# A change to a kernel

A Trainium2 kernel in Tile for eight cores. Each change is traced through the code before it is run; then its result is given, and at the end why.

## The inputs

From the reference program:

~~~python
D_MODEL = 2048
BATCH = 1
SEQ = 512
DEPTH = 2
N_EVEN = (DEPTH + 1) // 2
N_ODD = DEPTH // 2
W_A = D_MODEL // 2
W_B = D_MODEL // 2
HEAD_DIM = 64
CONV_A = 3
CONV_B = 31
W_C = D_MODEL
POOL_WINDOWS = (2, 4, 8, 16)
N_POOL_GROUPS = len(POOL_WINDOWS)
G_C = W_C // N_POOL_GROUPS
EVEN_IN = 4 * W_A + 3 * W_B
ODD_IN = 2 * W_C
EPS = 1e-6
kernel_name = "hybrid_shortconv_conformer_pool_sandwich"
_drawn_inputs = setup_float32
def setup_float32(seed: int = 0) -> dict:
    key = jax.random.key(0)
    ks = jax.random.split(key, 24)
    f32 = jnp.float32
    def nrm(k, shape, scale):
        return jax.random.normal(k, shape, f32) * scale
    def gain(k, shape):
        return 1.0 + 0.05 * jax.random.normal(k, shape, f32)
    return {
        "x": jax.random.normal(ks[0], (BATCH, SEQ, D_MODEL), f32),
        "e_norm_pre": gain(ks[1], (N_EVEN, D_MODEL)),
        "e_norm_post": gain(ks[2], (N_EVEN, D_MODEL)),
        "e_w_in": nrm(ks[3], (N_EVEN, D_MODEL, EVEN_IN), D_MODEL ** -0.5),
        "e_a_conv": nrm(ks[4], (N_EVEN, CONV_A, W_A), CONV_A ** -0.5),
        "e_b_conv": nrm(ks[5], (N_EVEN, CONV_B, W_B), CONV_B ** -0.5),
        "e_b_conv_bias": nrm(ks[6], (N_EVEN, W_B), 0.02),
        "e_b_ln_g": gain(ks[7], (N_EVEN, W_B)),
        "e_b_ln_b": nrm(ks[8], (N_EVEN, W_B), 0.02),
        "e_w_out": nrm(ks[9], (N_EVEN, W_A + W_B, D_MODEL), (W_A + W_B) ** -0.5),
        "o_norm_pre": gain(ks[10], (N_ODD, D_MODEL)),
        "o_norm_post": gain(ks[11], (N_ODD, D_MODEL)),
        "o_w_in": nrm(ks[12], (N_ODD, D_MODEL, ODD_IN), D_MODEL ** -0.5),
        "o_c_w": nrm(ks[13], (N_ODD, N_POOL_GROUPS, G_C, G_C), G_C ** -0.5),
        "o_c_b": nrm(ks[14], (N_ODD, N_POOL_GROUPS, G_C), 0.02),
        "o_c_scale": gain(ks[15], (N_ODD, W_C)),
        "o_w_out": nrm(ks[16], (N_ODD, W_C, D_MODEL), W_C ** -0.5),
    }
def setup_float32(seed=0):
    import zlib
    import numpy as np
    out = dict(_drawn_inputs(seed))
    spreads = {}
    factors = {'e_b_conv_bias': 3.101, 'e_b_ln_b': 6.75}
    for name, (base, spread) in spreads.items():
        noise = np.random.default_rng([zlib.crc32(name.encode()), seed]).standard_normal(out[name].shape)
        drawn = base * np.exp(spread * noise) if base else spread * noise
        out[name] = __import__('jax').numpy.asarray(drawn.astype(out[name].dtype))
    for name, factor in factors.items():
        out[name] = (out[name] * factor).astype(out[name].dtype)
    return out
def setup_inputs():
    return {k: jnp.asarray(v).astype(jnp.bfloat16) for k, v in setup_float32(0).items()}
~~~

## The kernel

This version passes the check below.

~~~python
import contextlib
import ml_dtypes
import numpy as np
from concourse import mybir
import concourse.bass as bass
from concourse.libnrt import PhysicalAddress
from concourse.replica_groups import get_dma_mask_from_physical, logical_to_physical_core_id
AF = mybir.ActivationFunctionType
ALU = mybir.AluOpType
AX = mybir.AxisListType
ALL = ("core_a", "core_b", "hbm")
EPS = 1e-6
D = 2048
WB = 1024
def input_shard_spec():
    return {
        "e_norm_post": (None, ALL),
        "e_a_conv": (None, None, ALL),
        "e_b_conv": (None, None, ALL),
        "e_b_conv_bias": (None, ALL),
        "e_b_ln_g": (None, ALL),
        "e_b_ln_b": (None, ALL),
        "e_w_out": (None, None, ALL),
        "o_norm_pre": (None, ALL),
        "o_norm_post": (None, ALL),
        "o_c_w": (None, ("core_a", "core_b"), None, "hbm"),
        "o_c_b": (None, ("core_a", "core_b"), "hbm"),
        "o_c_scale": (None, ALL),
        "o_w_out": (None, None, ALL),
    }
def pool_bands():
    i, o = np.arange(128)[:, None], np.arange(128)[None, :]
    out = np.zeros((4, 128, 3, 128), np.float32)
    for g in range(4):
        w = 2 << g
        inside = ((i <= o) & (o - i < w)).astype(np.float32)
        out[g, :, 0] = inside / w - (i == o)
        out[g, :, 1] = (o - (i - 128) < w).astype(np.float32) / w
        out[g, :, 2] = inside / np.minimum(o + 1, w) - (i == o)
    return out.astype(ml_dtypes.bfloat16)
def tap_masks():
    k = np.arange(32)[:, None]
    shift, step = k % 4 == np.arange(4)[None, :], k // 4 == np.arange(8)[None, :]
    return np.concatenate([shift, step], 1).astype(ml_dtypes.bfloat16)
def kernel(tc, ins, outs):
    nc = tc.nc
    bf = mybir.dt.bfloat16
    f32 = mybir.dt.float32
    i32 = mybir.dt.int32
    x, out = ins["x"], outs[0]
    PSUM = bass.MemoryType.PSUM
    ET = mybir.EngineType
    SYNC = mybir.DependencyInfo(mybir.DependencyClass.Sync, mybir.DependencyReason.DATA)
    def after(inst, other):
        tc.add_manual_dep(inst.ins, other.ins.name, SYNC, reason="pace")
    with (
        tc.tile_pool(name="sb", bufs=1) as P,
        tc.tile_pool(name="wk", bufs=2) as W,
        tc.tile_pool(name="pacc", bufs=4, space=PSUM) as PA,
        tc.tile_pool(name="ptr", bufs=2, space=PSUM) as PT,
        tc.tile_pool(name="pms", bufs=2, space=PSUM) as PM,
    ):
        xt = P.tile([128, 4, 256], bf, name="xt")
        hT = [P.tile([128, 8, 4, 64], bf, name=f"hT{i}") for i in range(4)]
        w0 = [P.tile([128, 16, 128], bf, name=f"w0_{b}") for b in range(7)]
        wo0 = P.tile([128, 16, 256], bf, name="wo0")
        w1 = [P.tile([128, 16, 256], bf, name=f"w1_{b}") for b in range(2)]
        cw = P.tile([128, 4, 256], bf, name="cw")
        wo1 = P.tile([128, 16, 256], bf, name="wo1")
        xo = P.tile([128, 4, 256], bf, name="xo")
        gp0 = P.tile([128, 256], bf, name="gp0")
        gp1 = P.tile([128, 256], bf, name="gp1")
        g0r = P.tile([16, 128], bf, name="g0r")
        prm = P.tile([16, 128], bf, name="prm")
        wr = P.tile([32, 128], bf, name="wr")
        tapm = P.tile([32, 12], bf, name="tapm")
        uA = [P.tile([128, 8, 256], bf, name=f"uA{h}") for h in range(2)]
        uB = [P.tile([128, 8, 256], bf, name=f"uB{h}") for h in range(2)]
        h1 = [P.tile([128, 8, 2, 128], bf, name=f"h1_{q}") for q in range(4)]
        pp = [P.tile([128, 2, 128], bf, name=f"pp{q}") for q in range(4)]
        band = P.tile([128, 3, 128], bf, name="band")
        u1 = [hT[q].rearrange("p r k t -> p (r k t)") for q in range(4)]
        u1 = [t.rearrange("p (r c t) -> p r c t", r=8, c=2) for t in u1]
        orx = [P.tile([128, 8, 256], bf, name=f"orx{q}") for q in range(4)]
        lnr = [P.tile([128, 8, 4], f32, name=f"lnr{h}") for h in range(2)]
        ysr = [P.tile([128, 8, 4], f32, name=f"ysr{q}") for q in range(4)]
        zsr = [P.tile([128, 8, 1], f32, name=f"zsr{q}") for q in range(4)]
        warm = P.tile([128, 1], f32, name="warm")
        nc.vector.memset(warm[:], 0.0)
        nc.vector.memset(wr[:], 0.0)
        nc.vector.memset(prm[:], 0.0)
        dma = nc.sync.dma_start
        nc.scalar.dma_start(out=g0r[:], in_=ins["e_norm_pre"][0].rearrange("(k p) -> k p", p=128))
        nc.scalar.dma_start(out=wr[0:31], in_=ins["e_b_conv"][0])
        pid = nc.partition_id()
        nc.scalar.activation(warm[:], warm[:], AF.Silu)
        xv = x[0].rearrange("(t p) d -> p t d", p=128)
        wv = ins["e_w_in"][0].rearrange("(k p) (b n) -> p k b n", p=128, b=7)
        AX_, AB_, AC_, AZ_, BV_, BG_, BZ_ = range(7)
        xr = x[0].rearrange("(h t) (k j c) -> h j t k c", h=2, j=2, k=4)
        for h in range(2):
            dma(out=xt[64 * h : 64 * h + 64], in_=xr[h][:, bass.ds(pid * 32, 32)])
        def load_w0(b, k0, k1):
            return dma(out=w0[b][:, k0:k1], in_=wv[:, k0:k1, b, bass.ds(pid * 128, 128)])
        load_w0(BG_, 0, 8)
        load_w0(BG_, 8, 16)
        load_w0(BV_, 0, 4)
        gated = [load_w0(BV_, k, k + 4) for k in (4, 8, 12)]
        paced = gated[1:]
        for b in (AX_, AC_, BZ_, AZ_, AB_):
            if b in (AX_, AC_):
                paced.append(load_w0(b, 0, 8))
                paced.append(load_w0(b, 8, 16))
            else:
                paced.append(load_w0(b, 0, 16))
        paced.append(dma(out=xo[:], in_=xv[:, :, bass.ds(pid * 256, 256)]))
        wo0v = ins["e_w_out"][0].rearrange("(k p) n -> p k n", p=128)
        w1v = ins["o_w_in"][0].rearrange("(k p) (b n) -> p k b n", p=128, b=2)
        wo1v = ins["o_w_out"][0].rearrange("(k p) n -> p k n", p=128)
        for k0 in (8, 0):
            paced.append(dma(out=wo0[:, k0 : k0 + 8], in_=wo0v[:, k0 : k0 + 8]))
        for b in range(2):
            for k0 in (0, 8):
                paced.append(
                    dma(out=w1[b][:, k0 : k0 + 8], in_=w1v[:, k0 : k0 + 8, b, bass.ds(pid * 256, 256)])
                )
        cwv = ins["o_c_w"][0, 0].rearrange("(j k p) n -> p j k n", p=128, j=2)
        for j in range(2):
            paced.append(dma(out=cw[:, 2 * j : 2 * j + 2], in_=cwv[:, bass.ds((pid + j) % 2, 1)]))
        bands = nc.inline_tensor(pool_bands(), name="pool_bands")
        paced.append(dma(out=band[:], in_=bands[bass.ds(pid // 2, 1)]))
        for k0 in (0, 8):
            paced.append(dma(out=wo1[:, k0 : k0 + 8], in_=wo1v[:, k0 : k0 + 8]))
        for i in range(2, len(paced)):
            after(paced[i], paced[i - 2])
        last_loads = paced[-2:]
        ident = P.tile([128, 128], bf, name="ident")
        ones = P.tile([128, 256], bf, name="ones")
        mhalf = P.tile([128, 2], f32, name="mhalf")
        nc.vector.memset(ones[:], 1.0)
        nc.vector.memset(mhalf[:], -0.5)
        nc.gpsimd.affine_select(
            out=ident[:], in_=ones[:, 0:128], pattern=[[-1, 128]], compare_op=ALU.is_equal,
            fill=0.0, base=0, channel_multiplier=1,
        )
        def pw(dst, src):
            nc.gpsimd.tensor_tensor(out=dst, in0=src, in1=mhalf[0 : src.shape[0], 0 : src.shape[1]], op=ALU.pow)
        g0c = P.tile([128, 16], f32, name="g0c")
        xg = P.tile([128, 4, 4, 64], bf, name="xg")
        hx = [P.tile([128, 4, 64], bf, name=f"hx{i}") for i in range(4)]
        pair = P.tile([128, 64], f32, name="pair")
        for h in range(2):
            nc.vector.tensor_tensor(
                out=pair[:, 32 * h : 32 * h + 32], in0=ident[:, 64 * h : 64 * h + 32],
                in1=ident[:, 64 * h + 32 : 64 * h + 64], op=ALU.add,
            )
        def xnorm():
            pp = PM.tile([128, 512], f32, name="pm")
            nc.tensor.matmul(pp[:, 0:16], lhsT=g0r[:], rhs=ident[0:16, 0:16], start=True, stop=True)
            nc.vector.tensor_copy(g0c[:], pp[:, 0:16])
            ss = P.tile([128, 2], f32, name="ss")
            junk = [P.tile([128, 2, 256], bf, name=f"junk{i}") for i in range(2)]
            nc.scalar.activation(junk[0][:], xt[:, 0:2], AF.Square, scale=D ** -0.5, accum_out=ss[:, 0:1])
            nc.vector.tensor_tensor_reduce(
                out=junk[1][:], in0=xt[:, 2:4], in1=xt[:, 2:4], op0=ALU.mult, op1=ALU.add,
                scale=1.0 / D, scalar=0.0, accum_out=ss[:, 1:2],
            )
            ps = [PT.tile([128, 8, 64], f32, name="pT").rearrange("p a b -> p (a b)") for _ in range(2)]
            def tp(i):
                for kk in range(2):
                    nc.tensor.matmul(
                        ps[i // 2][:, (2 * (i % 2) + kk) * 128 :][:, 0:128], lhsT=xt[:, i, kk * 128 : kk * 128 + 128],
                        rhs=ident[:], start=True, stop=True,
                    )
            tp(0)
            tp(1)
            nc.tensor.matmul(pp[0:64, 16:18], lhsT=pair[:], rhs=ss[:], start=True, stop=True)
            tp(2)
            tp(3)
            ms = P.tile([64, 1], f32, name="ms")
            nc.vector.tensor_scalar(
                out=ms[:], in0=pp[0:64, 16:17], scalar1=pp[0:64, 17:18], scalar2=EPS, op0=ALU.add, op1=ALU.add
            )
            r = P.tile([64, 1], f32, name="r0")
            pw(r[:], ms[:])
            dr = P.tile([64, 64], bf, name="dr")
            def gain(i):
                nc.vector.tensor_tensor(
                    out=xg[:, i].rearrange("p (j k) (h t) -> p k h j t", j=2, h=2),
                    in0=ps[i // 2][:, (i % 2) * 256 : (i % 2) * 256 + 256].rearrange("p (k h j t) -> p k h j t", k=2, h=2, j=2),
                    in1=g0c[:, 4 * i : 4 * i + 4].rearrange("p (j k) -> p k j", j=2).unsqueeze(2).unsqueeze(4).to_broadcast([128, 2, 2, 2, 32]),
                    op=ALU.mult,
                )
            def scale(i):
                last = nc.vector.tensor_tensor(
                    out=hx[i][:], in0=xg[:, i], in1=pp[:, 64:128].unsqueeze(1).to_broadcast([128, 4, 64]), op=ALU.mult
                )
                bcast(
                    hT[i].rearrange("p r k t -> p r (k t)"), hx[i].rearrange("p k t -> p (k t)"),
                    "R p f -> S p R f", hT[i][:],
                )
                if i:
                    after(gated[i - 1], last)
            gain(0)
            nc.vector.tensor_scalar(out=dr[:], in0=ident[0:64, 0:64], scalar1=r[:, 0:1], scalar2=None, op0=ALU.mult)
            nc.tensor.matmul(pp[:, 64:128], lhsT=ones[0:64, 0:128], rhs=dr[:], start=True, stop=True)
            gain(1)
            scale(0)
            scale(1)
            gain(2)
            scale(2)
            gain(3)
            scale(3)
        def warmup():
            wp = PA.tile([128, 512], f32, name="acc")
            for i in range(18):
                nc.tensor.matmul(wp[:, 0:256], lhsT=ident[:], rhs=ones[:], start=True, stop=True)
        rows, todo = {}, []
        def param_loads():
            nrow = 0
            load = nc.gpsimd.dma_start
            load(out=tapm[:], in_=nc.inline_tensor(tap_masks(), name="tap_masks")[:, :])
            for name, ap in (
                ("bbias", ins["e_b_conv_bias"][:, :]),
                ("aconv", ins["e_a_conv"][0]),
                ("lng", ins["e_b_ln_g"][:, :]),
                ("lnb", ins["e_b_ln_b"][:, :]),
                ("g1", ins["o_norm_pre"][0].rearrange("(k p) -> k p", p=128)),
                ("cb", ins["o_c_b"][0, 0].rearrange("(k p) -> k p", p=128)),
                ("cs", ins["o_c_scale"][0].rearrange("(k p) -> k p", p=128)),
            ):
                n = ap.shape[0]
                rows[name] = nrow
                todo.append((prm[nrow : nrow + n, :], ap))
                nrow += n
            for dst, ap in todo[:3]:
                load(out=dst, in_=ap)
        def late_param_loads():
            for dst, ap in todo[3:]:
                nc.gpsimd.dma_start(out=dst, in_=ap)
            nc.gpsimd.dma_start(out=gp0[:], in_=ins["e_norm_post"][0].partition_broadcast(128))
            nc.gpsimd.dma_start(out=gp1[:], in_=ins["o_norm_post"][0].partition_broadcast(128))
        pc = P.tile([128, 16], f32, name="pc")
        wcol = P.tile([128, 32], bf, name="wcol")
        sel = P.tile([128, 32], bf, name="sel")
        wst = P.tile([128, 32, 32], bf, name="wst")
        dgA = P.tile([128, 3, 128], bf, name="dgA")
        wm = P.tile([32, 4, 4, 32], bf, name="wm")
        def tap_rows():
            for c in range(4):
                nc.vector.tensor_tensor(
                    out=wm[:, c], in0=wr[:, 32 * c : 32 * c + 32].unsqueeze(1).to_broadcast([32, 4, 32]),
                    in1=tapm[:, 0:4].unsqueeze(2).to_broadcast([32, 4, 32]), op=ALU.mult,
                )
            for s in range(4):
                nc.vector.tensor_scalar(
                    out=sel[32 * s : 32 * s + 32], in0=ident[32 * s : 32 * s + 32, 32 * s : 32 * s + 32],
                    scalar1=0.5, scalar2=None, op0=ALU.mult,
                )
        def params():
            pp = PM.tile([128, 512], f32, name="pm")
            for c in range(4):
                nc.tensor.matmul(
                    pp[:, 8 * c : 8 * c + 8], lhsT=wm[:, c].rearrange("k s m -> k (s m)"), rhs=tapm[:, 4:12],
                    start=True, stop=True,
                )
            nc.tensor.matmul(pp[:, 32:48], lhsT=prm[:], rhs=ident[0:16, 0:16], start=True, stop=True)
            nc.vector.tensor_copy(wcol[:], pp[:, 0:32])
            nc.vector.tensor_copy(pc[:], pp[:, 32:48])
            nc.vector.tensor_tensor(
                out=wst[:], in0=sel[:].unsqueeze(1).to_broadcast([128, 32, 32]),
                in1=wcol[:].unsqueeze(2).to_broadcast([128, 32, 32]), op=ALU.mult,
            )
            for j in range(3):
                nc.vector.tensor_scalar(
                    out=dgA[:, j], in0=ident[:], scalar1=col("aconv", j), scalar2=None, op0=ALU.mult
                )
        def col(name, i=0):
            c = rows[name] + i
            return pc[:, c : c + 1]
        yst = [P.tile([128, 4], f32, name=f"yst{q}") for q in range(4)]
        def xstat():
            for q in range(4):
                jk = W.tile([128, 256], bf, name="jk")
                nc.scalar.activation(jk[:], xo[:, q], AF.Square, scale=D ** -0.5, accum_out=yst[q][:, 3:4])
        glu = P.tile([128, 30 + 512], bf, name="glu")
        acx = P.tile([128, 2 + 512], bf, name="acx")
        nc.vector.memset(glu[:, 0:30], 0.0)
        nc.vector.memset(acx[:, 0:2], 0.0)
        im = [P.tile([128, 4, 284], bf, name=f"im{h}") for h in range(2)]
        for t in im:
            nc.vector.memset(t[96:128, :, 280:284], 0.0)
        def im2col(h):
            for c in range(4):
                eng = nc.gpsimd if c == 3 else nc.vector
                for s in range(4):
                    n = 284 if s < 3 else 283
                    eng.tensor_copy(
                        im[h][32 * s : 32 * s + 32, c, 0:n],
                        glu[32 * c : 32 * c + 32, 256 * h + s : 256 * h + s + n],
                    )
        ths = {}
        def gat(h, pg):
            ths[h] = P.tile([128, 256], bf, name=f"th{h}")
            nc.scalar.activation(ths[h][:], pg[:, 0:256], AF.Tanh, scale=0.5)
        def val(h, pv):
            nc.vector.scalar_tensor_tensor(
                out=glu[:, 30 + 256 * h : 286 + 256 * h], in0=ths[h][:], scalar=1.0, in1=pv[:, 0:256],
                op0=ALU.add, op1=ALU.mult,
            )
        cbt = [P.tile([128, 256], bf, name=f"cb{h}") for h in range(2)]
        def convB(h):
            ps = PA.tile([128, 512], f32, name="acc")
            for j in range(8):
                for c in range(4):
                    nc.tensor.matmul(
                        ps[32 * c : 32 * c + 32, 0:256], lhsT=wst[:, 8 * c + j], rhs=im[h][:, c, 4 * j : 4 * j + 256],
                        start=(j == 0), stop=(j == 7), tile_position=(0, 32 * c),
                    )
            sq = P.tile([128, 256], bf, name="sq", bufs=2)
            nc.scalar.activation(cbt[h][:], ps[:, 0:256], AF.Identity, bias=col("bbias"))
            nc.scalar.activation(sq[:], ps[:, 0:256], AF.Square, bias=col("bbias"))
            return sq
        def lnstat(h, sq):
            pst = PM.tile([128, 512], f32, name="pm")
            for tt in range(2):
                sl = slice(tt * 128, tt * 128 + 128)
                nc.tensor.matmul(pst[:, tt : tt + 1], lhsT=cbt[h][:, sl], rhs=ones[:, 0:1], start=True, stop=True)
                nc.tensor.matmul(pst[:, 2 + tt : 3 + tt], lhsT=sq[:, sl], rhs=ones[:, 0:1], start=True, stop=True)
            st = P.tile([128, 4], f32, name=f"lst{h}")
            nc.vector.tensor_copy(st[:], pst[:, 0:4])
            bcast(lnr[h][:], st[:], "R p f -> S p R f", lnr[h][:])
        def sum8(dst, src):
            nc.vector.tensor_reduce(out=dst, in_=src.rearrange("p r f -> p f r"), axis=AX.X, op=ALU.add)
        def lnscal(h):
            sm = W.tile([128, 4], f32, name="lsm")
            sum8(sm[:], lnr[h][:])
            mu = W.tile([128, 2], f32, name="lmu")
            nc.vector.tensor_scalar(out=mu[:], in0=sm[:, 0:2], scalar1=1.0 / WB, scalar2=None, op0=ALU.mult)
            ex = W.tile([128, 2], f32, name="lex")
            nc.vector.tensor_scalar(
                out=ex[:], in0=sm[:, 2:4], scalar1=1.0 / WB, scalar2=EPS, op0=ALU.mult, op1=ALU.add
            )
            m2 = W.tile([128, 2], f32, name="lm2")
            nc.vector.tensor_tensor(out=m2[:], in0=mu[:], in1=mu[:], op=ALU.mult)
            var = W.tile([128, 2], f32, name="lvar")
            nc.vector.tensor_tensor(out=var[:], in0=ex[:], in1=m2[:], op=ALU.subtract)
            nc.vector.tensor_scalar(out=var[:], in0=var[:], scalar1=EPS, scalar2=None, op0=ALU.max)
            a = W.tile([128, 2], f32, name="la")
            pw(a[:], var[:])
            b = W.tile([128, 2], f32, name="lb")
            nc.vector.scalar_tensor_tensor(
                out=b[:], in0=mu[:], scalar=-1.0, in1=a[:], op0=ALU.mult, op1=ALU.mult
            )
            dg = P.tile([128, 2, 2, 128], bf, name="ldg", bufs=2)
            for tt in range(2):
                for i, s in enumerate((a, b)):
                    nc.vector.tensor_scalar(
                        out=dg[:, i, tt], in0=ident[:], scalar1=s[:, tt : tt + 1], scalar2=None, op0=ALU.mult
                    )
            return dg
        def lnapply(h, dg, sbz):
            pb = PM.tile([128, 512], f32, name="pm")
            for i in range(2):
                nc.tensor.matmul(
                    pb[:, i * 256 : i * 256 + 256], lhsT=ones[:, 0:128], rhs=dg[:, i].rearrange("p t f -> p (t f)"),
                    start=True, stop=True,
                )
            t1 = P.tile([128, 256], f32, name="lt1", bufs=2)
            nc.vector.tensor_tensor(out=t1[:], in0=cbt[h][:], in1=pb[:, 0:256], op=ALU.mult)
            nc.vector.tensor_tensor(out=t1[:], in0=t1[:], in1=pb[:, 256:512], op=ALU.add)
            sy = P.tile([128, 256], bf, name="lsy", bufs=2)
            nc.scalar.activation(sy[:], t1[:], AF.Silu, scale=col("lng"), bias=col("lnb"))
            ub = P.tile([128, 256], bf, name=f"ub{h}")
            nc.vector.tensor_tensor(out=ub[:], in0=sy[:], in1=sbz[:], op=ALU.mult)
            bcast(uB[h][:], ub[:], "R p f -> S p R f", uB[h][:])
        def mm0(h, b, ks=range(16), ps=None):
            if ps is None:
                ps = PA.tile([128, 512], f32, name="acc")
            for k in ks:
                nc.tensor.matmul(
                    ps[:, 0:256].rearrange("p (r t) -> p r t", r=8), lhsT=w0[b][:, k], rhs=hT[k // 4][:, :, k % 4, 32 * h : 32 * h + 32],
                    start=(k == 0), stop=(k == 15),
                )
            return ps
        def silu_of(ps, name):
            t = P.tile([128, 256], bf, name=name, bufs=2)
            nc.scalar.activation(t[:], ps[:, 0:256], AF.Silu)
            return t
        saz = {}
        axs = {}
        def ax(h, ps):
            axs[h] = P.tile([128, 256], bf, name="axs", bufs=2)
            nc.scalar.copy(axs[h][:], ps[:, 0:256])
        def ac(h):
            ps = mm0(h, AC_)
            nc.vector.tensor_tensor(
                out=acx[:, 2 + 256 * h : 258 + 256 * h], in0=ps[:, 0:256], in1=axs[h][:], op=ALU.mult
            )
        def az(h):
            saz[h] = silu_of(mm0(h, AZ_), "saz")
        czs = {}
        def aconv(h):
            pca = PA.tile([128, 512], f32, name="acc")
            for j in range(3):
                nc.tensor.matmul(
                    pca[:, 0:256], lhsT=dgA[:, j], rhs=acx[:, 256 * h + j : 256 * h + j + 256],
                    start=(j == 0), stop=(j == 2),
                )
            czs[h] = P.tile([128, 256], bf, name="cz", bufs=2)
            nc.vector.tensor_tensor(out=czs[h][:], in0=pca[:, 0:256], in1=saz[h][:], op=ALU.mult)
        def ab(h, ps):
            ua = P.tile([128, 256], bf, name=f"ua{h}")
            nc.vector.tensor_tensor(out=ua[:], in0=ps[:, 0:256], in1=czs[h][:], op=ALU.mult)
            bcast(uA[h][:], ua[:], "R p f -> S p R f", uA[h][:])
        def bz(h):
            return silu_of(mm0(h, BZ_), "sbz")
        ygt = {}
        lps = {}
        def l0mm(q, ks):
            h, tt = q // 2, q % 2
            if q not in lps:
                lps[q] = PA.tile([128, 512], f32, name="acc")
            for k in ks:
                src = uA[h][:, k] if k < 8 else uB[h][:, k - 8]
                nc.tensor.matmul(
                    lps[q][:, 0:256], lhsT=src[:, tt * 128 : tt * 128 + 128], rhs=wo0[:, k],
                    start=(k == 8), stop=(k == 7),
                )
        B_ROWS, A_ROWS = range(8, 16), range(8)
        def l0st1(q):
            ps = lps[q]
            yg = P.tile([128, 256], bf, name=f"yg{q}")
            ygt[q] = yg
            nc.vector.tensor_tensor(out=yg[:], in0=ps[:, 0:256], in1=gp0[:], op=ALU.mult)
            jk = W.tile([128, 256], bf, name="jk")
            nc.scalar.activation(jk[:], ps[:, 0:256], AF.Square, scale=D ** -0.5, accum_out=yst[q][:, 0:1])
        def l0st2(q):
            st, yg = yst[q], ygt[q]
            jk2 = W.tile([128, 256], bf, name="jk2")
            nc.vector.tensor_tensor_reduce(
                out=jk2[:], in0=yg[:], in1=xo[:, q], op0=ALU.mult, op1=ALU.add,
                scale=2.0 / D, scalar=0.0, accum_out=st[:, 1:2],
            )
            jk3 = W.tile([128, 256], bf, name="jk3")
            nc.scalar.activation(jk3[:], yg[:], AF.Square, scale=D ** -0.5, accum_out=st[:, 2:3])
            bcast(ysr[q][:], st[:], "R p f -> S p R f", ysr[q][:])
        x1 = [P.tile([128, 256], f32, name=f"x1_{q}") for q in range(4)]
        vn = [P.tile([128, 256], bf, name=f"vn{q}") for q in range(4)]
        r1s, sms, r2s, es = {}, {}, {}, {}
        def h1a(q):
            sm = sms[q] = P.tile([128, 4], f32, name=f"ysm{q}")
            sum8(sm[:], ysr[q][:])
            ms = W.tile([128, 1], f32, name="yms")
            nc.vector.tensor_scalar(out=ms[:], in0=sm[:, 0:1], scalar1=EPS, scalar2=None, op0=ALU.add)
            r1s[q] = P.tile([128, 1], f32, name=f"yr1_{q}")
            pw(r1s[q][:], ms[:])
            rec = W.tile([128, 1], f32, name="yrec")
            nc.vector.reciprocal(rec[:], ms[:])
            e = es[q] = P.tile([128, 1], f32, name=f"ye{q}")
            nc.vector.scalar_tensor_tensor(
                out=e[:], in0=sm[:, 2:3], scalar=rec[:, 0:1], in1=sm[:, 3:4], op0=ALU.mult, op1=ALU.add
            )
        def h1b(q):
            b = W.tile([128, 1], f32, name="yb")
            nc.vector.scalar_tensor_tensor(
                out=b[:], in0=sms[q][:, 1:2], scalar=r1s[q][:, 0:1], in1=es[q][:], op0=ALU.mult, op1=ALU.add
            )
            nc.vector.tensor_scalar(out=b[:], in0=b[:], scalar1=0.0, scalar2=EPS, op0=ALU.max, op1=ALU.add)
            r2s[q] = P.tile([128, 1], f32, name=f"yr2_{q}")
            pw(r2s[q][:], b[:])
        hps, dgs = {}, {}
        def h1g(q):
            dg = dgs[q] = W.tile([128, 2, 128], bf, name="ydg")
            nc.vector.tensor_scalar(
                out=dg[:, 0], in0=ident[:], scalar1=r2s[q][:, 0:1], scalar2=None, op0=ALU.mult
            )
            nc.vector.tensor_scalar(
                out=dg[:, 1], in0=ident[:], scalar1=r1s[q][:, 0:1], scalar2=r2s[q][:, 0:1],
                op0=ALU.mult, op1=ALU.mult,
            )
        def h1m(q):
            yg, dg = ygt[q], dgs[q]
            hps[q] = [PT.tile([128, 8, 64], f32, name="pT").rearrange("p a b -> p (a b)") for _ in range(2)]
            for c in range(2):
                o = hps[q][c][:, 0:128]
                cs = slice(c * 128, c * 128 + 128)
                nc.tensor.matmul(o, lhsT=xo[:, q, cs], rhs=dg[:, 0], start=True, stop=False)
                nc.tensor.matmul(o, lhsT=yg[:, cs], rhs=dg[:, 1], start=False, stop=True)
        def h1d(q):
            h, qq = q // 2, q % 2
            ps = hps[q]
            hs = P.tile([128, 2, 128], bf, name=f"hs{q}")
            nc.scalar.mul(hs[:, 0], ps[0][:, 0:128], col("g1", 0))
            nc.vector.tensor_scalar(out=hs[:, 1], in0=ps[1][:, 0:128], scalar1=col("g1", 1), scalar2=None, op0=ALU.mult)
            bcast(h1[q][:], hs[:], "R p c f -> S p R c f", h1[q][:])
        def h1e(q):
            nc.vector.scalar_tensor_tensor(
                out=x1[q][:], in0=ygt[q][:], scalar=r1s[q][:, 0:1], in1=xo[:, q], op0=ALU.mult, op1=ALU.add
            )
        def vmm(q):
            ps = PA.tile([128, 512], f32, name="acc")
            for k in range(16):
                nc.tensor.matmul(
                    ps[:, 0:256], lhsT=h1[q][:, k // 2, k % 2], rhs=w1[0][:, k], start=(k == 0), stop=(k == 15)
                )
            i = nc.scalar.copy(vn[q][:], ps[:, 0:256])
            if q == 1:
                after(last_loads[0], i)
        pds = {}
        def p2p(dst_of, src, s, target_of, engines=(ET.Pool,)):
            for arm in tc.SwitchCoreId(list(engines), n=128):
                r = arm.logical % 8
                n = 0
                if target_of(r) != r:
                    phys = logical_to_physical_core_id(arm.logical - r + target_of(r))
                    pa = PhysicalAddress.from_phys(phys)
                    mask = get_dma_mask_from_physical(arm.pa.phys, phys)
                    cc.remote_dma(
                        dst_of(r), src, remote_sem=s, pid=pa.pnc, routing_id=pa.rid, dma_engine_mask=mask,
                        local_sem=psent,
                    )
                    n = mask.bit_count()
                yield r, n
        def pool(q):
            ps = PM.tile([128, 512], f32, name="pm")
            for c in range(2):
                o = ps[:, c * 128 : c * 128 + 128]
                cs = slice(c * 128, c * 128 + 128)
                nc.tensor.matmul(o, lhsT=vn[q][:, cs], rhs=band[:, 2 if q == 0 else 0], start=True, stop=(q == 0))
                if q:
                    nc.tensor.matmul(o, lhsT=vn[q - 1][:, cs], rhs=band[:, 1], start=False, stop=True)
            pd = pds[q] = P.tile([128, 2, 128], bf, name=f"pd{q}")
            nc.vector.tensor_copy(pd[:].rearrange("p c f -> p (c f)"), ps[:, 0:256])
            s = sem()
            for r, n in p2p(lambda r: pp[q][:], pd[:], s, lambda r: r ^ 1):
                cc.wait_inc(s, n, acquire=[pp[q][:]])
        zst = {}
        zps = {}
        def zmm(q, c):
            if c == 0:
                zst[q] = P.tile([128, 2, 128], bf, name=f"zs{q}")
                zps[q] = PA.tile([128, 512], f32, name="acc")
            ps, zs = zps[q], zst[q]
            for k in range(16):
                nc.tensor.matmul(
                    ps[:, c * 128 : c * 128 + 128], lhsT=w1[1][:, k, c * 128 : c * 128 + 128],
                    rhs=h1[q][:, k // 2, k % 2], start=(k == 0), stop=(k == 15),
                )
            if c == 1:
                nc.scalar.activation(zs[:].rearrange("p c f -> p (c f)"), ps[:, 0:256], AF.Silu)
                for i in range(2):
                    nc.scalar.mul(zs[:, i], zs[:, i], col("cs", i))
        def gmm(q):
            us = P.tile([128, 2, 128], bf, name=f"us{q}")
            ps = PM.tile([128, 512], f32, name="pm")
            for c in range(2):
                o = ps[:, c * 128 : c * 128 + 128]
                for k in range(4):
                    src = pds[q] if k < 2 else pp[q]
                    nc.tensor.matmul(
                        o, lhsT=cw[:, k, c * 128 : c * 128 + 128], rhs=src[:, k % 2],
                        start=(k == 0), stop=(k == 3),
                    )
            for c in range(2):
                nc.vector.scalar_tensor_tensor(
                    out=us[:, c], in0=ps[:, c * 128 : c * 128 + 128], scalar=col("cb", c), in1=zst[q][:, c],
                    op0=ALU.add, op1=ALU.mult,
                )
            bcast(u1[q][:], us[:], "R p c f -> S p R c f", u1[q][:])
        y1g = {}
        def l1out(q):
            ps = PA.tile([128, 512], f32, name="acc")
            st = P.tile([128, 1], f32, name=f"zst{q}")
            yg = y1g[q] = P.tile([128, 256], f32, name=f"y1g{q}")
            for k in range(16):
                nc.tensor.matmul(
                    ps[:, 0:256], lhsT=u1[q][:, k // 2, k % 2], rhs=wo1[:, k], start=(k == 0), stop=(k == 15)
                )
            jk = W.tile([128, 256], bf, name="jk")
            nc.scalar.activation(jk[:], ps[:, 0:256], AF.Square, scale=D ** -0.5, accum_out=st[:, 0:1])
            nc.vector.tensor_tensor(out=yg[:], in0=ps[:, 0:256], in1=gp1[:], op=ALU.mult)
            bcast(zsr[q][:], st[:], "R p f -> S p R f", zsr[q][:])
        def l1fin(q):
            sm = W.tile([128, 1], f32, name="zsm")
            sum8(sm[:], zsr[q][:])
            nc.vector.tensor_scalar(out=sm[:], in0=sm[:], scalar1=EPS, scalar2=None, op0=ALU.add)
            r = W.tile([128, 1], f32, name="zr")
            pw(r[:], sm[:])
            o = orx[q][:, 0]
            nc.vector.scalar_tensor_tensor(
                out=o, in0=y1g[q][:], scalar=r[:, 0:1], in1=x1[q][:], op0=ALU.mult, op1=ALU.add
            )
            s = sem()
            for rank, n in p2p(lambda r: orx[q][:, r], o, s, lambda r: 0, (ET.Pool, ET.SP)):
                assert n == (0 if rank == 0 else 16 if rank < 4 else 8)
                if rank == 0:
                    cc.wait_inc(s, 3 * 16 + 4 * 8, acquire=[orx[q][:]])
                    dma(out=out[0, q * 128 : q * 128 + 128, :].rearrange("p (r f) -> p r f", r=8), in_=orx[q][:])
                if q == 3:
                    cc.wait_inc(
                        psent, 4 * 16 + 4 * n, acquire_for_writing=[t[:] for t in pds.values()], block_collective=True
                    )
        S = []
        with tc.collective(
            replica_groups=[list(range(8))],
            shared_outs=[t[:] for g in (hT, uA, uB, h1, pp, orx, lnr, ysr, zsr) for t in g],
            sems=36,
        ) as cc:
            pool_sems = list(cc.sems)
            def sem():
                S.append(pool_sems[len(S)])
                return S[-1]
            sent = sem()
            psent = sem()
            sources = []
            def bcast(dst, src, pattern, whole):
                s = sem()
                cc.remote_dma_broadcast_einops(dst, src, remote_sem=s, repeat=pattern, local_sem=sent)
                sources.append(src)
                cc.wait_inc(s, 16, acquire=[whole])
            with tc.manual_schedule(engines={ET.PE, ET.DVE, ET.Activation, ET.Pool}):
                param_loads()
                xnorm()
                late_param_loads()
                tap_rows()
                warmup()
                g, v = [None, None], [None, None]
                for i in range(4):
                    ks = range(4 * i, 4 * i + 4)
                    for h in range(2):
                        g[h] = mm0(h, BG_, ks, g[h])
                    for h in range(2):
                        v[h] = mm0(h, BV_, ks, v[h])
                for h in range(2):
                    gat(h, g[h])
                for h in range(2):
                    val(h, v[h])
                    im2col(h)
                g = [None, None]
                for ks in (range(8), range(8, 16)):
                    for h in range(2):
                        g[h] = mm0(h, AX_, ks, g[h])
                for h in range(2):
                    ax(h, g[h])
                params()
                sq0 = convB(0)
                ac(0)
                lnstat(0, sq0)
                ac(1)
                sq1 = convB(1)
                ps = mm0(0, BZ_)
                dg0 = lnscal(0)
                sbz0 = silu_of(ps, "sbz")
                lnstat(1, sq1)
                lnapply(0, dg0, sbz0)
                az(0)
                xstat()
                dg1 = lnscal(1)
                aconv(0)
                ab(0, mm0(0, AB_))
                sbz1 = bz(1)
                lnapply(1, dg1, sbz1)
                az(1)
                aconv(1)
                l0mm(0, B_ROWS)
                l0mm(0, A_ROWS)
                l0st1(0)
                l0st2(0)
                ab(1, mm0(1, AB_))
                h1a(0)
                h1b(0)
                l0mm(1, B_ROWS)
                l0mm(1, A_ROWS)
                l0st1(1)
                l0st2(1)
                l0mm(2, B_ROWS)
                h1g(0)
                h1m(0)
                h1d(0)
                l0mm(3, B_ROWS)
                l0mm(2, A_ROWS)
                h1a(1)
                h1b(1)
                l0st1(2)
                l0st2(2)
                l0mm(3, A_ROWS)
                h1g(1)
                h1m(1)
                h1d(1)
                l0st1(3)
                l0st2(3)
                vmm(0)
                h1e(0)
                h1a(2)
                h1b(2)
                zmm(0, 0)
                h1g(2)
                h1a(3)
                zmm(0, 1)
                h1m(2)
                h1d(2)
                h1b(3)
                h1g(3)
                pool(0)
                vmm(1)
                h1m(3)
                h1d(3)
                h1e(1)
                zmm(1, 0)
                pool(1)
                zmm(1, 1)
                gmm(0)
                h1e(2)
                h1e(3)
                vmm(2)
                gmm(1)
                vmm(3)
                pool(2)
                l1out(0)
                pool(3)
                zmm(2, 0)
                zmm(2, 1)
                l1fin(0)
                gmm(2)
                zmm(3, 0)
                zmm(3, 1)
                gmm(3)
                l1out(1)
                l1out(2)
                l1fin(1)
                l1out(3)
                l1fin(2)
                l1fin(3)
            cc.wait_inc(
                sent, len(sources) * nc.gpsimd.remote_dma_broadcast_local_sem_inc,
                acquire_for_writing=sources, block_collective=True,
            )
~~~

## The check

Each version is built for the chip and then run in the instruction-level simulator with its race detector on. The run must end, and the outputs must be finite and agree with the reference within bounds. A version can fail by a data race, a semaphore race, a deadlock, NaN or inf, wrong values, a read of memory that it has not written, or a refusal by the build. The simulator fills memory that was never written with NaN and refuses most reads of bytes that still belong to an earlier tile. Tile gives a tile its slot at its first write; tiles of one tag take their slots in the order in which the code first writes them, while other ready work may be reordered; a deadlock over slots is found when the kernel is built.

## Change 1, to the kernel above

~~~diff
--- before.py
+++ after.py
@@ -14,6 +14,7 @@
 WB = 1024
 def input_shard_spec():
     return {
+        "x": (None, ALL, None),
         "e_norm_post": (None, ALL),
         "e_a_conv": (None, None, ALL),
         "e_b_conv": (None, None, ALL),
@@ -71,7 +72,8 @@
         gp0 = P.tile([128, 256], bf, name="gp0")
         gp1 = P.tile([128, 256], bf, name="gp1")
         g0r = P.tile([16, 128], bf, name="g0r")
-        prm = P.tile([16, 128], bf, name="prm")
+        prm = P.tile([8, 128], bf, name="prm")
+        prl = P.tile([8, 128], bf, name="prl")
         wr = P.tile([32, 128], bf, name="wr")
         tapm = P.tile([32, 12], bf, name="tapm")
         uA = [P.tile([128, 8, 256], bf, name=f"uA{h}") for h in range(2)]
@@ -89,22 +91,25 @@
         nc.vector.memset(warm[:], 0.0)
         nc.vector.memset(wr[:], 0.0)
         nc.vector.memset(prm[:], 0.0)
+        nc.vector.memset(prl[:], 0.0)
         dma = nc.sync.dma_start
+        xr = x[0].rearrange("t (k j c) -> j t k c", j=2, k=4)
+        dma(out=xt[0:64], in_=xr[0])
+        nc.scalar.dma_start(out=xt[64:128], in_=xr[1])
+        pid = nc.partition_id()
         nc.scalar.dma_start(out=g0r[:], in_=ins["e_norm_pre"][0].rearrange("(k p) -> k p", p=128))
         nc.scalar.dma_start(out=wr[0:31], in_=ins["e_b_conv"][0])
-        pid = nc.partition_id()
         nc.scalar.activation(warm[:], warm[:], AF.Silu)
-        xv = x[0].rearrange("(t p) d -> p t d", p=128)
         wv = ins["e_w_in"][0].rearrange("(k p) (b n) -> p k b n", p=128, b=7)
         AX_, AB_, AC_, AZ_, BV_, BG_, BZ_ = range(7)
-        xr = x[0].rearrange("(h t) (k j c) -> h j t k c", h=2, j=2, k=4)
-        for h in range(2):
-            dma(out=xt[64 * h : 64 * h + 64], in_=xr[h][:, bass.ds(pid * 32, 32)])
         def load_w0(b, k0, k1):
             return dma(out=w0[b][:, k0:k1], in_=wv[:, k0:k1, b, bass.ds(pid * 128, 128)])
         load_w0(BG_, 0, 8)
         load_w0(BG_, 8, 16)
         load_w0(BV_, 0, 4)
+        xsend = nc.dram_tensor("xsend", (64, 2048), bf).ap()
+        xrecv = nc.dram_tensor("xrecv", (512, 256), bf).ap()
+        dma(out=xsend, in_=x[0])
         gated = [load_w0(BV_, k, k + 4) for k in (4, 8, 12)]
         paced = gated[1:]
         for b in (AX_, AC_, BZ_, AZ_, AB_):
@@ -113,7 +118,6 @@
                 paced.append(load_w0(b, 8, 16))
             else:
                 paced.append(load_w0(b, 0, 16))
-        paced.append(dma(out=xo[:], in_=xv[:, :, bass.ds(pid * 256, 256)]))
         wo0v = ins["e_w_out"][0].rearrange("(k p) n -> p k n", p=128)
         w1v = ins["o_w_in"][0].rearrange("(k p) (b n) -> p k b n", p=128, b=2)
         wo1v = ins["o_w_out"][0].rearrange("(k p) n -> p k n", p=128)
@@ -149,11 +153,7 @@
         xg = P.tile([128, 4, 4, 64], bf, name="xg")
         hx = [P.tile([128, 4, 64], bf, name=f"hx{i}") for i in range(4)]
         pair = P.tile([128, 64], f32, name="pair")
-        for h in range(2):
-            nc.vector.tensor_tensor(
-                out=pair[:, 32 * h : 32 * h + 32], in0=ident[:, 64 * h : 64 * h + 32],
-                in1=ident[:, 64 * h + 32 : 64 * h + 64], op=ALU.add,
-            )
+        nc.vector.tensor_tensor(out=pair[:], in0=ident[:, 0:64], in1=ident[:, 64:128], op=ALU.add)
         def xnorm():
             pp = PM.tile([128, 512], f32, name="pm")
             nc.tensor.matmul(pp[:, 0:16], lhsT=g0r[:], rhs=ident[0:16, 0:16], start=True, stop=True)
@@ -186,9 +186,9 @@
             dr = P.tile([64, 64], bf, name="dr")
             def gain(i):
                 nc.vector.tensor_tensor(
-                    out=xg[:, i].rearrange("p (j k) (h t) -> p k h j t", j=2, h=2),
-                    in0=ps[i // 2][:, (i % 2) * 256 : (i % 2) * 256 + 256].rearrange("p (k h j t) -> p k h j t", k=2, h=2, j=2),
-                    in1=g0c[:, 4 * i : 4 * i + 4].rearrange("p (j k) -> p k j", j=2).unsqueeze(2).unsqueeze(4).to_broadcast([128, 2, 2, 2, 32]),
+                    out=xg[:, i].rearrange("p (j k) t -> p k j t", j=2),
+                    in0=ps[i // 2][:, (i % 2) * 256 : (i % 2) * 256 + 256].rearrange("p (k j t) -> p k j t", k=2, j=2),
+                    in1=g0c[:, 4 * i : 4 * i + 4].rearrange("p (j k) -> p k j", j=2).unsqueeze(3).to_broadcast([128, 2, 2, 64]),
                     op=ALU.mult,
                 )
             def scale(i):
@@ -211,9 +211,11 @@
             scale(2)
             gain(3)
             scale(3)
+            bcast(xrecv, xsend, "R t (S c) -> S (R t) c", xrecv, "rearrange")
+            dma(out=xo[:], in_=xrecv.rearrange("(q p) c -> p q c", p=128))
         def warmup():
             wp = PA.tile([128, 512], f32, name="acc")
-            for i in range(18):
+            for i in range(15):
                 nc.tensor.matmul(wp[:, 0:256], lhsT=ident[:], rhs=ones[:], start=True, stop=True)
         rows, todo = {}, []
         def param_loads():
@@ -231,7 +233,8 @@
             ):
                 n = ap.shape[0]
                 rows[name] = nrow
-                todo.append((prm[nrow : nrow + n, :], ap))
+                dst = prm if nrow < 5 else prl
+                todo.append((dst[nrow % 5 if nrow < 5 else nrow - 5 :][0:n, :], ap))
                 nrow += n
             for dst, ap in todo[:3]:
                 load(out=dst, in_=ap)
@@ -240,7 +243,8 @@
                 nc.gpsimd.dma_start(out=dst, in_=ap)
             nc.gpsimd.dma_start(out=gp0[:], in_=ins["e_norm_post"][0].partition_broadcast(128))
             nc.gpsimd.dma_start(out=gp1[:], in_=ins["o_norm_post"][0].partition_broadcast(128))
-        pc = P.tile([128, 16], f32, name="pc")
+        pc = P.tile([128, 8], f32, name="pc")
+        pcl = P.tile([128, 8], f32, name="pcl")
         wcol = P.tile([128, 32], bf, name="wcol")
         sel = P.tile([128, 32], bf, name="sel")
         wst = P.tile([128, 32, 32], bf, name="wst")
@@ -264,9 +268,9 @@
                     pp[:, 8 * c : 8 * c + 8], lhsT=wm[:, c].rearrange("k s m -> k (s m)"), rhs=tapm[:, 4:12],
                     start=True, stop=True,
                 )
-            nc.tensor.matmul(pp[:, 32:48], lhsT=prm[:], rhs=ident[0:16, 0:16], start=True, stop=True)
+            nc.tensor.matmul(pp[:, 32:40], lhsT=prm[:], rhs=ident[0:8, 0:8], start=True, stop=True)
             nc.vector.tensor_copy(wcol[:], pp[:, 0:32])
-            nc.vector.tensor_copy(pc[:], pp[:, 32:48])
+            nc.vector.tensor_copy(pc[:], pp[:, 32:40])
             nc.vector.tensor_tensor(
                 out=wst[:], in0=sel[:].unsqueeze(1).to_broadcast([128, 32, 32]),
                 in1=wcol[:].unsqueeze(2).to_broadcast([128, 32, 32]), op=ALU.mult,
@@ -275,9 +279,13 @@
                 nc.vector.tensor_scalar(
                     out=dgA[:, j], in0=ident[:], scalar1=col("aconv", j), scalar2=None, op0=ALU.mult
                 )
+        def late_params():
+            pp = PM.tile([128, 512], f32, name="pm")
+            nc.tensor.matmul(pp[:, 0:8], lhsT=prl[:], rhs=ident[0:8, 0:8], start=True, stop=True)
+            nc.vector.tensor_copy(pcl[:], pp[:, 0:8])
         def col(name, i=0):
             c = rows[name] + i
-            return pc[:, c : c + 1]
+            return pc[:, c : c + 1] if c < 5 else pcl[:, c - 5 : c - 4]
         yst = [P.tile([128, 4], f32, name=f"yst{q}") for q in range(4)]
         def xstat():
             for q in range(4):
@@ -379,7 +387,7 @@
                 ps = PA.tile([128, 512], f32, name="acc")
             for k in ks:
                 nc.tensor.matmul(
-                    ps[:, 0:256].rearrange("p (r t) -> p r t", r=8), lhsT=w0[b][:, k], rhs=hT[k // 4][:, :, k % 4, 32 * h : 32 * h + 32],
+                    ps[:, 0:256].rearrange("p (r t) -> p r t", r=4), lhsT=w0[b][:, k], rhs=hT[k // 4][:, 4 * h : 4 * h + 4, k % 4],
                     start=(k == 0), stop=(k == 15),
                 )
             return ps
@@ -604,8 +612,9 @@
         S = []
         with tc.collective(
             replica_groups=[list(range(8))],
-            shared_outs=[t[:] for g in (hT, uA, uB, h1, pp, orx, lnr, ysr, zsr) for t in g],
-            sems=36,
+            shared_outs=[t[:] for g in (hT, uA, uB, h1, pp, orx, lnr, ysr, zsr) for t in g]
+            + [xrecv],
+            sems=37,
         ) as cc:
             pool_sems = list(cc.sems)
             def sem():
@@ -614,9 +623,9 @@
             sent = sem()
             psent = sem()
             sources = []
-            def bcast(dst, src, pattern, whole):
+            def bcast(dst, src, pattern, whole, form="repeat"):
                 s = sem()
-                cc.remote_dma_broadcast_einops(dst, src, remote_sem=s, repeat=pattern, local_sem=sent)
+                cc.remote_dma_broadcast_einops(dst, src, remote_sem=s, local_sem=sent, **{form: pattern})
                 sources.append(src)
                 cc.wait_inc(s, 16, acquire=[whole])
             with tc.manual_schedule(engines={ET.PE, ET.DVE, ET.Activation, ET.Pool}):
@@ -630,6 +639,8 @@
                     ks = range(4 * i, 4 * i + 4)
                     for h in range(2):
                         g[h] = mm0(h, BG_, ks, g[h])
+                    if i == 1:
+                        params()
                     for h in range(2):
                         v[h] = mm0(h, BV_, ks, v[h])
                 for h in range(2):
@@ -643,12 +654,12 @@
                         g[h] = mm0(h, AX_, ks, g[h])
                 for h in range(2):
                     ax(h, g[h])
-                params()
                 sq0 = convB(0)
                 ac(0)
                 lnstat(0, sq0)
                 ac(1)
                 sq1 = convB(1)
+                late_params()
                 ps = mm0(0, BZ_)
                 dg0 = lnscal(0)
                 sbz0 = silu_of(ps, "sbz")
~~~

### Trace

1. Hunks in order.
 - Spec: `x` is split over its 512 tokens, giving [1, 64, 2048] per core.
 - `prm` shrinks to 8 rows; `prl` [8, 128] is new and zeroed.
 - `xt` is loaded from the local shard by two queues; `pid` is taken after them.
 - DRAM `xsend` (64, 2048) and `xrecv` (512, 256) appear; the paced `xo` load goes.
 - `pair` and `gain` get new layouts.
 - A broadcast `xsend` to `xrecv` and a load of `xo` end `xnorm`; warmup drops to 15.
 - Parameter rows are split at 5, between `pc` and `pcl`; `late_params` takes one more `pm` tile.
 - `mm0` reads `hT[...][:, 4h:4h+4, k%4]`.
 - `shared_outs` gains `xrecv`; `sems=37`; `bcast` gains `form`.
 - `params()` moves to i == 1.

2. The load of `xt`. `xr = x[0].rearrange("t (k j c) -> j t k c", j=2, k=4)` gives c = 256 and `xr[0]` = [64, 4, 256], which fits `xt[0:64]`. `xr[1]` fits `xt[64:128]`. So partition 64j+t, block k, column c holds feature 512k + 256j + c of local token t. All 128 partitions are written before the Square, the reduce and the transposes read them. The addresses need no `pid`, so its later place is harmless.

3. Does the mean square still pair the right partitions? `pair[p, m]` is 1 at p = m and p = m+64, for m 0..63. The matmul into `pp[0:64, 16:18]` adds j = 0 and j = 1 of token m, and `ms` adds the two accumulator columns, which cover k = 0, 1 and k = 2, 3. All 2048 features are counted once. Both inputs of the add start at partition 0 in SBUF, so the quadrant rule for Vector inputs is not touched.

4. `gain` for i = 0, 1, 3. `tp(i)` writes two blocks kk of 128 columns, each ordered 64j + t. The view `"p (k j t) -> p k j t"` on 256 columns has k = 2, j = 2, t = 64. The output slot is 2j + k of `xg[:, i]`, and the gain column is 4i + 2j + k. Feature 512i + 256j + 128kk + p is 128(4i+2j+kk) + p, so i = 0 uses columns 0..3, i = 1 columns 4..7, i = 3 columns 12..15. Shapes agree as [128, 2, 2, 64]. `scale` multiplies by r in column t of `pp[:, 64:128]`, from `dr` whose diagonal is in the same token order. Only one input of each is in PSUM.

5. `mm0`. `hT[i]` is [p, r, k, t] with t 0..63 now consecutive local tokens, so the global token is 64r + t. For h = 0, r is 0..3 and tokens are 0..255; for h = 1, r is 4..7 and tokens are 256..511. The output view with r = 4 is [128, 4, 64], matching the right operand. `glu`, `acx` and `im` therefore receive natural order as before. Core order as shard order is the same assumption that `bass.ds(pid * 128, 128)` on weights and ALL-split gains make together: `pid // 2` selects the pool group split by core_a, core_b.

6. Parameter rows. bbias is row 0, aconv 1..3, lng 4, lnb 5, g1 6..7, cb 8..9, cs 10..11. Slices: bbias `prm[0:][0:1]`, aconv `prm[1:][0:3]`, lng `prm[4:][0:1]`; lnb `prl[0:1]`, g1 `prl[1:3]`, cb `prl[3:5]`, cs `prl[5:7]`. Rows left over are zeroed. `todo[:3]` is exactly the `prm` part. `col` gives `pc` for c < 5 and `pcl[:, c-5]` otherwise: lnb 0, g1 1..2, cb 3..4, cs 5..6. The matmuls are K = 8 with [8, 8] identity; output `pp[:, 32:40]` has the width of `pc`.

7. Are `pc`, `pcl` written before use? `params()` comes before `convB(0)` (bbias) and `aconv`. `late_params()` comes after `convB(1)`, before `lnapply(0)`, the first use of `col("lnb")`. g1, cb and cs are later still. `rows` is filled by `param_loads()`, called first.

8. Could the move of `params()` stall an engine in a circle? On TensorE it follows the BG products of i = 1 and waits for `wm`, `tapm` and `prm`. `wm` comes from `tap_rows()`, which stands earlier on VectorE after `xnorm`; the loads are issued on Pool before `xnorm`. VectorE then waits only for the params matmul. Nothing earlier on VectorE waits on later TensorE work.

9. `pm` slots (2): xnorm A, params B, lnstat(0) A, late_params B, lnstat(1) A, lnapply(0) B. Slot A is freed by the last `scale` read, then by the `st` copy of lnstat(0). Slot B is freed by the `wcol`/`pc` copies, then by the `pcl` copy, which VectorE issues before `lnscal(0)`. Each release precedes the next demand on its engine. The four `acc` slots of g and v are untouched by it.

10. Semaphores. Broadcasts: hT 4, lnr 2, uB 2, uA 2, ysr 4, h1 4, u1 4, zsr 4 = 26; pool 4, l1fin 4, sent and psent 2: 36. One more broadcast gives 37, as declared. `sources` grows with it, so the final wait on `sent` scales.

11. Exchange of x. Pattern `"R t (S c) -> S (R t) c"`: c = 256, rows 64R + t on core S, a [512, 256] result covering every row of `xrecv`. The `xo` view is [128, 4, 256] with row 128q + p, columns of core S: the same contents as the removed load. Does anything order it? `xsend` is written by a traced DMA and read by the traced remote DMA; `cc.wait_inc(s, 16, acquire=[whole])` names `xrecv`, and the `xo` load reads that. `xrecv` is among `shared_outs`. Whether the `rearrange=` form also posts 16 at the receiver, and the same local increment, is in code not printed; the Trainium skill does not say.

12. Can the `xo` load get stuck on SP behind the `wo1` loads, which wait for `vmm(1)`'s copy through `after(last_loads[0], i)`? `h1m(0)` needs `xo` before that copy. SP is not in the manual engine list, so its order comes from the scheduler, which places an instruction after those it depends on. `wo1` depends on `vmm(1)`, which follows `h1m(0)` on TensorE, which depends on the `xo` load, so the load is placed first. The gated BV loads need only `scale` of the local x.

13. Pacing: with `xo` out of `paced`, pairs shift by one, yet each load still waits on an earlier one. Warmup count alters only a scratch bank. New SBUF bytes are a few hundred per partition.

14. Weighing: layouts, rows, slots and counts all close on printed lines. The riskiest new access is the `xo` read of `xrecv`, closed by `acquire=[whole]` with the wait for 16, subject to the unprinted increments of the `rearrange` form. The forecast is a pass.

Verdict before the run: it passes the check (chance of passing: 80 in 100).

### Result

The version passed the check.

## Why change 1 passed

A near version read memory that it had not written, or went out of bounds:

~~~text
concourse.bass_interp.WorkerFailure: Worker process crashed during simulation: 1 (exit code 1), 2 (exit code 1), 3 (exit code 1), 4 (exit code 1), 5 (exit code 1), 7 (exit code 1), 8 (exit code 1)
Worker 1 raised ValueError: xt_109: access pattern [[65536, 2], [256, 256], [1, 256]] at element offset 0, with 2-byte elements, spans bytes [0, 131072) of each partition, counted from the tensor's first byte there, but the tensor's bytes there are [0, 2048). On trn2 a run past the end does not wrap into the next partition: it lands on whatever is allocated after the tensor in the same one. Keep the access inside the tensor, or allocate one tensor that covers the whole range
[cut]
~~~

From that version to this one:

~~~diff
--- before.py
+++ after.py
@@ -94,8 +94,7 @@
         nc.vector.memset(prl[:], 0.0)
         dma = nc.sync.dma_start
-        dma(
-            out=xt[:].rearrange("(j t) k c -> j t k c", j=2),
-            in_=x[0].rearrange("t (k j c) -> j t k c", j=2, k=4),
-        )
+        xr = x[0].rearrange("t (k j c) -> j t k c", j=2, k=4)
+        dma(out=xt[0:64], in_=xr[0])
+        nc.scalar.dma_start(out=xt[64:128], in_=xr[1])
         pid = nc.partition_id()
         nc.scalar.dma_start(out=g0r[:], in_=ins["e_norm_pre"][0].rearrange("(k p) -> k p", p=128))
~~~

The easiest place to break was the load of `xt`, whose 128 partitions hold j and t together. The near version wrote it in one DMA with `xt[:].rearrange("(j t) k c -> j t k c", j=2)`. That makes j, of 2 values, the leading dim and leaves t as a later dim that steps whole partitions.

The message prints the result: `[[65536, 2], [256, 256], [1, 256]]`. The step 65536 is 64 rows of 4 × 256 elements. The 64 t and 4 k values are folded into 256 runs of 256 elements, which is 131072 bytes in a partition where `xt` has 2048.

The deciding rule is in the message (a run past the end does not wrap into the next partition) and in the Trainium skill's page on DMA: the partition comes from dim 0 only, and later steps stay in that partition's row.

The lines `dma(out=xt[0:64], in_=xr[0])` and `nc.scalar.dma_start(out=xt[64:128], in_=xr[1])` obey it. Each destination has its 64 partitions leading and 1024 elements per row. The j step stays on the DRAM side, in `xr`. Together they write all 128 partitions before `xnorm` reads them. The pass is a simulator result; a chip was not run.

The trace in hindsight. The forecast was right. Step 2 decided it for the lines the near version differs in, by fitting [64, 4, 256] to `xt[0:64]`; it checked shape and coverage without naming the dim-0 rule.

Step 13 is false in "each load still waits on an earlier one": the loop starts at 2, so `paced[0]` and `paced[1]`, the last two gated loads, wait on `scale` instead.

Step 11's doubt about the receiver is closed: `rearrange=` is a push, 8 senders adding 2 each, so 16 at each receiver, and `acquire=` orders the `xo` load behind it. The local increment of that form stays unprinted; only the pass supports it. Step 12 is false in giving the wait for `vmm(1)`'s copy to both `wo1` loads: `after(last_loads[0], i)` names only the first, and the second is tied by the loop to `paced[-3]`, the load of `band`. Step 12 also leaned on the scheduler's order on SP, which is not printed, and step 5 on shard order; the pass supports both for this build.

To carry over. When a DMA into SBUF is regrouped so that a tile's partition axis is split in two, check that dim 0 of the SBUF side still carries every partition; splitting the DMA, with the extra axis kept on the DRAM side, satisfies the rule.
